# A change to a kernel

A Trainium2 kernel in Tile. Each change is traced through the code before it is run; then its result is given, and at the end why.

## The inputs

From the reference program:

~~~python
D_MODEL = 1024
BATCH = 1
SEQ = 256
DEPTH = 1
HEAD_DIM = 64
HEADS_DIFF = 4
HEADS_MOBA = 8
N_HEADS_TOTAL = HEADS_DIFF + HEADS_MOBA
DIFF_WIDTH = HEADS_DIFF * 2 * HEAD_DIM
MOBA_WIDTH = HEADS_MOBA * HEAD_DIM
MIX_WIDTH = DIFF_WIDTH + MOBA_WIDTH
IN_PROJ_WIDTH = 3 * MIX_WIDTH
DIFF_Q_BLOCK = 128
MOBA_BLOCK = 256
MOBA_TOPK = 3
MOBA_Q_CHUNK = 16
NUM_BUCKETS = 32
MAX_DISTANCE = 2048
N_GROUPS = 4
EXPERTS_PER_GROUP = 8
N_EXPERTS = N_GROUPS * EXPERTS_PER_GROUP
EXPERTS_PER_TOKEN = 2
EXPERT_HIDDEN = 256
DISPATCH_CHUNK = 256
RMS_EPS = 1e-6
NEG_INF = -1e30
DEPTH_2 = 2
N_A = DEPTH_2 // 2
N_B = DEPTH_2 - N_A
EXPAND = 2
D_INNER = EXPAND * D_MODEL
SSM_HEAD_DIM = 64
SSM_HEADS = D_INNER // SSM_HEAD_DIM
HEADS_PER_GROUP = SSM_HEADS // N_GROUPS
D_STATE = 128
CONV_K = 4
CONV_DIM = D_INNER + 2 * N_GROUPS * D_STATE
IN_PROJ_DIM = 2 * D_INNER + 2 * N_GROUPS * D_STATE + SSM_HEADS
CHUNK = 128
DT_MIN = 0.001
DT_MAX = 0.1
SB_HEAD_DIM = 64
SB_BLOCK = 128
def setup_inputs(seed=0):
    out = dict(first_inputs(seed))
    for name, value in second_inputs(seed + 1).items():
        if name != "x":
            out[name + "_2"] = value
    return out
def setup_inputs(seed=0):
    import zlib
    import numpy as np
    out = dict(_drawn_inputs(seed))
    spreads = {}
    factors = {'lambda_q1': 8.0,
     'moba_q_g': 3.306,
     'moba_k_g': 3.092,
     'm_conv_b_2': 6.623,
     'm_D_2': 2.779,
     'kv_norm_2': 4.254,
     'k_norm_2': 8.0,
     's_norm_2': 4.474,
     'q_norm_2': 8.0,
     'ple_norm_2': 6.426}
    for name, (base, spread) in spreads.items():
        noise = np.random.default_rng([zlib.crc32(name.encode()), seed]).standard_normal(out[name].shape)
        drawn = base * np.exp(spread * noise) if base else spread * noise
        out[name] = __import__('jax').numpy.asarray(drawn.astype(out[name].dtype))
    for name, factor in factors.items():
        out[name] = (out[name] * factor).astype(out[name].dtype)
    return out
~~~

## The kernel

This version passes the check below. Parts that the changes do not touch are left out, as marked.

~~~python
import math
from contextlib import ExitStack
from itertools import islice
import concourse.bass as bass
import concourse.tile as tile
from concourse import mybir
from concourse._compat import with_exitstack
F = mybir.dt.float32
R = mybir.dt.float32r
BF = mybir.dt.bfloat16
I32 = mybir.dt.int32
AF = mybir.ActivationFunctionType
OP = mybir.AluOpType
AX = mybir.AxisListType
PSUM = bass.MemoryType.PSUM
DRAM = bass.MemoryType.DRAM
ENG = mybir.EngineType
P = 128
SEQ = 256
D = 1024
EPS = 1e-6
NEG = -1e30
NE = 32
CAP = 32
SM = {}
# ... lines 26 to 31 left out
SMW = _at
CS = {}
# ... lines 34 to 38 left out
CSW = _at
W386 = 386
NKEEP = 4
NMORE = 5
NREST = 1
NHALF = 3
NHALF_C = 4
LAG = 2
CUT = 42
TURNS = (10, 12)
DELAY = 3
WARM = 8
START = (4,0,3)
POOL_HALVES = (86, 92, 94, 96, 98, 100) + tuple(range(9, 56, 4))
TAIL = (8, 3, 3, 2, 1, 3, 2, 3, 2, 6)
MOE_END = 16 + 96 + 2
def merge(*parts):
    live = [[g, n, 0] for g, n in parts]
    while live:
        live.sort(key=lambda a: a[2] / a[1])
        a = live[0]
        a[2] += 1
        try:
            next(a[0])
        except StopIteration:
            live.remove(a)
def run(*gens):
    for g in gens:
        for _ in g:
            pass
def seq(*gens):
    for g in gens:
        yield from g
class Ring:
    def __init__(self, nc, specs, last):
        self.nc, self.specs, self.last = nc, specs, last
        self.pools, self.free = {}, {}
        self.tiles, self.where, self.issued, self.used, self.ended = {}, {}, 0, 0, 0
    def add(self, name, pool, slots, bufs=None, once=False):
        self.pools[name] = (pool, bufs or slots, once)
        self.free[name] = self.free.get(name, 0) + slots
        self.fill()
    def fill(self):
        while self.issued < len(self.specs):
            i = self.issued
            names = [n for n in self.pools if self.free[n] and (n == "w" or i < self.last)]
            if not names:
                return
            name = names[0]
            pool, bufs, _ = self.pools[name]
            t = pool.tile([P, 2048], F, name=f"w{i}", tag=name, bufs=bufs)
# ... lines 90 to 94 left out
    def take(self):
        t = self.tiles.pop(self.used)
        self.used += 1
        return t
    def issue(self):
        name = self.where[self.ended]
        if not self.pools[name][2]:
            self.free[name] += 1
        self.ended += 1
        self.fill()
class Halves:
    def __init__(self, tiles):
        self.tiles = tiles
    def __getitem__(self, key):
        k = key[1]
        if isinstance(k, slice):
            return self.tiles[k.start // 4][key[0], :, key[2], key[3]]
        return self.tiles[k // 4][key[0], k % 4, key[2], key[3]]
class Dense:
    def __init__(self, nc, ring, pool, bufs, plan):
        self.nc, self.ring, self.pool, self.bufs, self.plan, self.n = nc, ring, pool, bufs, plan, 0
        self.ready, self.left, self.cur, self.half, self.behind, self.after = [], 0, None, 0, None, None
        self.pieces, self.extra = None, None
    def allow(self, units):
        self.left += 2 * units
    def refill(self):
# ... lines 121 to 125 left out
        w = self.cur[:, self.half * 1024:(self.half + 1) * 1024]
        if self.extra is not None and self.n % (self.bufs + 1) == self.bufs:
            wh, wl = self.extra[:, 0], self.extra[:, 1]
        else:
            wh = self.pool.tile([P, 2, 512], R, name="wh", tag="wh", bufs=self.bufs)
            wl = self.pool.tile([P, 2, 512], R, name="wl", tag="wl", bufs=self.bufs)
# ... lines 132 to 140 left out
        if self.pieces:
            for j, early in enumerate(self.pieces):
                i = nc.vector.tensor_tensor(wl[:, j, :], w[:, 512 * j:512 * j + 512], wh[:, j, :].bitcast(F), op=OP.subtract)
                self.after(i, early)
# ... lines 145 to 149 left out
        else:
            nc.gpsimd.tensor_tensor(wl.rearrange("p a b -> p (a b)"), w, whf.bitcast(F), op=OP.subtract)
        self.ready.append((wh, wl))
        self.left -= 1
        self.half += 1
# ... lines 155 to 157 left out
    def pop(self):
        if not self.ready:
            self.refill()
        return self.ready.pop(0)
@with_exitstack
def tile_network(ctx, tc, A, out, dbg=None):
    nc = tc.nc
    dbg = dbg or {}
    pers = ctx.enter_context(tc.tile_pool(name="pers", bufs=1))
    ringp = ctx.enter_context(tc.tile_pool(name="ringp", bufs=1, reuse_waits="tile"))
    small = ctx.enter_context(tc.tile_pool(name="small", bufs=4))
    phM = ExitStack()
    ringx = phM.enter_context(tc.tile_pool(name="ringx", bufs=1, reuse_waits="tile"))
    psum = ctx.enter_context(tc.tile_pool(name="psum", bufs=1, space=PSUM))
    phP = ExitStack()
    banks = [phP.enter_context(tc.tile_pool(name="banksA", bufs=1, space=PSUM, reuse_waits="tile"))]
    nosync = mybir.DependencyInfo(mybir.DependencyClass.NoSync, mybir.DependencyReason.DATA)
    latest = {}
    def mm(o, lhsT, rhs, **kw):
        i = nc.tensor.matmul(o, lhsT, rhs, **kw)
        key = o.tensor.name
        if key in latest:
            tc.add_manual_dep(i.ins, latest[key], nosync, reason="order within a bank")
        latest[key] = i.ins.name
        return i
    def after(late, early):
        tc.add_manual_dep(late.ins, early.ins.name, nosync, reason="order")
    def ps(tag, bufs, pool=psum):
        return pool.tile([P, 512], F, name=tag, tag=tag, bufs=bufs)
    def ps_dn():
        return ps("dn", 3, banks[0])
    def ps_at():
        return ps("at", 2, banks[0])
    def ps_tp():
        return ps("tp", 2)
    def ps_pv():
        return ps("pv", 1)
    def pool(stack, name, side="left"):
        return stack.enter_context(tc.tile_pool(name=name, bufs=1, side=side, reuse_waits="tile"))
    def dump(name, ap):
        if name in dbg:
            nc.sync.dma_start(dbg[name], ap)
# ... lines 200 to 205 left out
    x = pers.tile([P, 2, D], F, name="x")
    cst = pers.tile([P, CSW], F, name="cst")
    sm = pers.tile([P, SMW], F, name="sm")
    idg = pers.tile([P, 184], F, name="idg")
    ident, gcs = idg[:, 0:P], idg[:, P:184]
    def C(n):
        return cst[:, CS[n][0]:CS[n][1]]
    def S(n, j=0, w=1):
        return sm[:, SM[n][0] + j:SM[n][0] + j + w]
# ... lines 215 to 223 left out
    first = ringx.tile([P, 2, D], F, name="first", tag="wt", bufs=2)
    u1 = Halves([ringx.tile([P, 4, 2, SEQ], R, name=f"u1{i}", tag="wu", bufs=2) for i in range(2)])
# ... lines 226 to 231 left out
    oh = work.tile([33, 384], F, name="oh", tag="wt", bufs=2)
    nc.sync.dma_start(oh, A["oh"])
    lamv = work.tile([P, 4, 64], F, name="lamv", tag="e", bufs=3)
    nc.sync.dma_start(lamv.rearrange("p a b -> p (a b)"),
                      bass.AP(tensor=A["lam"].tensor, offset=A["lam"].offset, ap=[[0, P], [1, 256]]))
    nc.sync.dma_start(cst, A["cst"])
    ring.add("w", ringp, NKEEP - 3, NKEEP)
    ring.add("wx", ringx, NMORE)
    mhalf = pers.tile([P, 1], F, name="mhalf")
    nc.vector.memset(mhalf, -0.5)
    def keep_warm(n, behind, bank=None):
        pz = bank or ps_tp()
        for _ in range(n):
            i = nc.tensor.matmul(pz[0:1, 0:SEQ], mhalf, mhalf.to_broadcast([P, SEQ]), start=True, stop=True)
            if behind:
                tc.add_manual_dep(i.ins, behind, nosync, reason="order")
            behind = i.ins.name
        return i
    def rsqrt(ss, n, inv):
        v = small.tile([P, n], F, name="rs_v", tag=f"rs_v{n}")
        nc.vector.tensor_scalar(v, ss, inv, EPS, op0=OP.mult, op1=OP.add)
        r = small.tile([P, n], F, name="rs_r", tag=f"rs_r{n}", bufs=6 if n == 1 else 4)
        nc.gpsimd.tensor_tensor(r, v, mhalf.to_broadcast([P, n]), op=OP.pow)
        return r
    def row_scale(tok, junk, behind):
        ss = small.tile([P, 1], F, name="ss", tag="ss")
        after(nc.scalar.activation(junk, x[:, tok, :], AF.Square, accum_out=ss), behind)
        return rsqrt(ss, 1, 1.0 / D)
    waiting = {}
    def feed(t, c, outs, src=None):
        if t == 0:
            waiting[c] = [ps_tp(), ps_tp()]
        pts = waiting[c]
        if src is None:
            src = x[:, t, 512 * c:512 * c + 512]
        for b in range(4):
            i = nc.tensor.transpose(pts[b // 2][:, b % 2 * SEQ + t * P:b % 2 * SEQ + t * P + P],
                                    src[:, b * P:(b + 1) * P], ident)
        latest["turned"] = i.ins.name
        if t == 0:
            return None
        for j, dst in outs:
            for b in range(4):
                k = 4 * c + b
                p2 = pts[b // 2][:, b % 2 * SEQ:b % 2 * SEQ + SEQ]
                hi = dst[:, k, 0, :]
                i = nc.scalar.activation(hi, p2, AF.Copy, scale=gain_of(j, k))
                i2 = nc.vector.scalar_tensor_tensor(dst[:, k, 1, :], p2, gain_of(j, k), hi.bitcast(F), op0=OP.mult,
                                                    op1=OP.subtract)
        return i, i2
    def gain_of(j, k):
        return gcs[:, 8 * j + k:8 * j + k + 1]
    def new_sums():
        return small.tile([P, 4], F, name="s4", tag="s4", bufs=2)
    def squares(t, c, junk, sums, scale=1.0 / 32):
        cs = slice(512 * c, 512 * c + 512)
        nc.scalar.activation(junk, x[:, t, cs], AF.Square, scale=scale, accum_out=sums[:, 2 * t + c:2 * t + c + 1])
    def scale_of(t, r, sums, eps=EPS):
        v_ = small.tile([P, 1], F, name="v_", tag="v_")
        i = nc.vector.tensor_scalar(v_, sums[:, 2 * t + 1:2 * t + 2], sums[:, 2 * t:2 * t + 1], eps, op0=OP.add,
                                    op1=OP.add)
        nc.gpsimd.tensor_tensor(r, v_, mhalf, op=OP.pow)
        return i
    later, latest_sums = [], []
    def tick():
        for a in later:
            a[0] -= 1
        for a in [a for a in later if a[0] <= 0]:
            later.remove(a)
            a[1]()
    def nat(dense, xT, groups, evac, bank=ps_dn, by_token=False):
        for group in groups:
            acc = [bank(), bank()]
            for ui, (c, kb) in enumerate(group):
                halves_ = []
                order = ((0, 0), (1, 0), (0, 1), (1, 1)) if by_token else ((0, 0), (0, 1), (1, 0), (1, 1))
                for at, (hf, tok) in enumerate(order):
                    if len(halves_) <= hf:
                        halves_.append(dense.pop())
                    wh, wl = halves_[hf]
                    ends = ui == len(group) - 1 and hf == 1
                    for k in range(2):
                        kk = kb + 2 * hf + k
                        xh = xT[:, kk, 0, tok * P:(tok + 1) * P]
                        xl = xT[:, kk, 1, tok * P:(tok + 1) * P]
                        mm(acc[tok], xh, wh[:, k, :], start=ui + hf + k == 0, stop=False)
                        mm(acc[tok], xh, wl[:, k, :], start=False, stop=False)
                        mm(acc[tok], xl, wh[:, k, :], start=False, stop=ends and k == 1)
                        yield
                    if ends:
                        evac(tok, c, acc[tok])
                    if at % 2:
                        tick()
                        if not by_token:
                            dense.refill()
                        elif at == 3:
                            dense.refill()
                            dense.refill()
    def trans(dense, xT, evac):
        acc = [ps_dn(), ps_dn()]
        for h4 in range(4):
            wh, wl = dense.pop()
            for fp in range(2):
                for k in range(2):
                    kk = 2 * h4 + k
                    for f in range(2):
                        fs = slice((2 * fp + f) * P, (2 * fp + f + 1) * P)
                        o = acc[fp][:, f * SEQ:(f + 1) * SEQ]
                        mm(o, wh[:, k, fs], xT[:, kk, 0, :], start=kk == 0 and f == 0, stop=False, skip_group_check=True)
                        mm(o, wh[:, k, fs], xT[:, kk, 1, :], start=False, stop=False, skip_group_check=True)
                        mm(o, wl[:, k, fs], xT[:, kk, 0, :], start=False, stop=kk == 7, skip_group_check=True)
                    yield
                if h4 == 3:
                    evac(fp, acc[fp].rearrange("p (f t) -> p f t", f=2))
            tick()
            dense.refill()
    def add_into_x(tok, c, acc):
        xs_ = x[:, tok, c * 512:(c + 1) * 512]
        return nc.vector.tensor_tensor(xs_, xs_, acc, op=OP.add)
    def head_norm(p, acc, rtok, gain, dst, tok, kb, back=False):
        sq = p.tile([P, 512], F, name="sq", tag="sq", bufs=2) if p else sqs_[tok]
        nc.scalar.activation(sq, acc, AF.Square, scale=rtok)
        s8 = small.tile([P, 8], F, name="s8", tag="s8")
        sums8 = nc.vector.tensor_reduce(s8, sq.rearrange("p (h d) -> p h d", h=8), axis=AX.X, op=OP.add)
        r = rsqrt(s8, 8, 1.0 / 64)
        def scaled():
            i = nc.vector.scalar_tensor_tensor(sq.rearrange("p (h d) -> p h d", h=8),
                                               acc.rearrange("p (h d) -> p h d", h=8), rtok,
                                               r[:, :, None].to_broadcast([P, 8, 64]), op0=OP.mult, op1=OP.mult)
            after(i, latest_sums[0])
        latest_sums[:] = [sums8]
        later.append([1, scaled])
        def turned():
            pt = ps_tp()
            for b in range(4):
                nc.tensor.transpose(pt[:, b * P:(b + 1) * P], sq[:, b * P:(b + 1) * P], ident)
            p4 = pt.rearrange("p (b t) -> p b t", b=4)
            nc.scalar.activation(dst[:, kb:kb + 4, tok * P:(tok + 1) * P], p4[:, :, ::-1] if back else p4, AF.Copy,
                                 scale=gain)
        later.append([DELAY, turned])
    dense = Dense(nc, ring, whl, NHALF - 1, ())
    dense.extra = ringx.tile([P, 2, 2, 512], R, name="whl", tag="wn", bufs=1)
    dense.allow(16)
    keep_warm(START[0], None, ps_pv())
    dense.refill()
    for c in range(2):
        for t in range(2):
            last = feed(t, c, [(0, u1)])
            if c == 0 and START[1 + t]:
                keep_warm(START[1 + t], latest["turned"], ps_pv())
        dense.refill()
    r1 = [row_scale(t, first[:, 0, :], last[0]) for t in range(2)]
    ring.add("wt", ringx, 2)
    gcol = pers.tile([P, 4], F, name="gcol")
    qT = {}
    qk = ringx.tile([P, 2, 4, SEQ], F, name="qk", tag="wq", bufs=1)
    qT["qd"], qT["kd"] = qk[:, 0], qk[:, 1]
    for n in ("qm", "km"):
        qT[n] = work.tile([P, 4, SEQ], F, name=n)
    vb = ringx.tile([P, 2, 1024], F, name="vb", tag="wv", bufs=1)
    vd = vb[:, 0, :].rearrange("p (t n) -> p t n", t=2)
    bias = [vb[:, 1, :].rearrange("p (h s) -> p h s", h=4)]
    wb = ringx.tile([P, 2048], F, name="wb", tag="ws", bufs=1)
    sqs_ = [wb[:, 512 * i:512 * i + 512] for i in range(2)]
    bias += [wb[:, 1024:2048].rearrange("p (h s) -> p h s", h=4), work.tile([P, 4, SEQ], F, name="bias2")]
    vm = work.tile([P, 2, 512], F, name="vm")
    yT = Halves([q.tile([P, 4, 2, SEQ], R, name=f"yT{i}", tag=f"pp{1 - i}") for i, q in enumerate((ppool, pp0))])
    def proj(names):
        for n in names:
            bank = ps_at if n == "qd" else ps_dn
            if n[0] == "v":
                dst = vd if n == "vd" else vm
                yield from nat(dense, u1, [[(0, 0), (0, 4)]],
                               lambda tok, c, acc: nc.scalar.activation(dst[:, tok, :], acc, AF.Copy, scale=r1[tok]),
                               bank, n == "vm")
            else:
                g = {"qd": gcol[:, 0:1], "kd": S("kg_d"), "qm": gcol[:, 1:2], "km": S("kg_m")}[n]
                yield from nat(dense, u1, [[(0, 0), (0, 4)]],
                               lambda tok, c, acc: head_norm(None, acc, r1[tok], g, qT[n], tok, 0, n[0] == "q"), bank,
                               n == "qm")
    exps, pairs = [], []
    def products(q, k, blk, both):
        pas = [ps_at() for _ in both]
        for cols, qs, ks in ((slice(0, P), slice(0, P), slice(0, P)), (slice(P, 384), slice(P, SEQ), slice(0, SEQ))):
            for pa, i in zip(pas, both):
                rows = slice(64 * i, 64 * i + 64)
                mm(pa[:, cols], q[rows, blk, qs], k[rows, blk, ks], start=True, stop=True)
        return pas
    def softmax(pa, b):
        e = work.tile([P, 384], F, name="e", tag="e", bufs=3)
        mx = small.tile([P, 2], F, name="mx", tag="mx")
        nc.vector.tensor_tensor_reduce(e[:, 0:P], pa[:, 0:P], b[:, P:SEQ], 1.0, -3e38, OP.add, OP.max, mx[:, 0:1])
        nc.vector.tensor_tensor_reduce(e[:, P:384], pa[:, P:384], b, 1.0, -3e38, OP.add, OP.max, mx[:, 1:2])
        nc.vector.tensor_scalar(mx, mx, -1.0, None, op0=OP.mult)
        sums = small.tile([P, 2], F, name="sums", tag="sums")
        exps.append(nc.scalar.activation(e[:, 0:P], e[:, 0:P], AF.Exp, bias=mx[:, 0:1], accum_out=sums[:, 0:1]))
        nc.scalar.activation(e[:, P:384], e[:, P:384], AF.Exp, bias=mx[:, 1:2], accum_out=sums[:, 1:2])
        ri = small.tile([P, 2], F, name="ri", tag="ri")
        nc.vector.reciprocal(ri, sums)
        return e, ri
    def scale_q(dst, src, r):
        nc.vector.tensor_scalar(dst[:, 0:P], src[:, 0:P], r[:, 0:1], None, op0=OP.mult)
        nc.vector.tensor_scalar(dst[:, P:384], src[:, P:384], r[:, 1:2], None, op0=OP.mult)
    def transposed(w):
        pt = ps_tp()
        for b in range(3):
            nc.tensor.transpose(pt[:, b * P:(b + 1) * P], w[:, b * P:(b + 1) * P], ident)
        wt = work.tile([P, 384], F, name="wt", tag="wt", bufs=2)
        nc.scalar.activation(wt, pt[:, 0:384], AF.Copy)
        return wt
    W = {}
    def diff_first(h):
        pas = products(qT["qd"], qT["kd"], h, (0, 1))
        e0, r0 = softmax(pas[0], bias[0][:, h, :])
        yield
        e1, r1_ = softmax(pas[1], bias[0][:, h, :])
        nl = small.tile([P, 2], F, name="nl", tag="nl")
        nc.vector.tensor_scalar(nl, r1_, nlam, None, op0=OP.mult)
        scale_q(e0, e0, r0)
        nc.vector.scalar_tensor_tensor(e0[:, 0:P], e1[:, 0:P], nl[:, 0:1], e0[:, 0:P], op0=OP.mult, op1=OP.add)
        nc.vector.scalar_tensor_tensor(e0[:, P:384], e1[:, P:384], nl[:, 1:2], e0[:, P:384], op0=OP.mult, op1=OP.add)
        W[h] = e0
    def forward(b, acc):
        two = [yT[:, b, i, slice(0, SEQ)].rearrange("p (t s) -> p t s", t=2) for i in range(2)]
        return two[0], two[1], acc[:, 0:SEQ].rearrange("p (t s) -> p t s", t=2)[:, :, ::-1]
    def diff_second(h):
        wt = transposed(W.pop(h))
        yield
        pv = ps_pv()
        vh = vd[:, :, h * P:(h + 1) * P]
        mm(pv[:, 0:P], wt[:, 0:P], vh[:, 0, :], start=True, stop=True)
        mm(pv[:, P:SEQ], wt[:, P:SEQ], vh[:, 0, :], start=True, stop=False)
        mm(pv[:, P:SEQ], wt[:, SEQ:384], vh[:, 1, :], start=False, stop=True)
        s2 = small.tile([P, 2], F, name="s2", tag="s2")
        o = work.tile([P, SEQ], F, name="o", tag="o", bufs=1)
        nc.scalar.activation(o[:, 0:P], pv[:, 0:P], AF.Square, accum_out=s2[:, 0:1])
        nc.scalar.activation(o[:, P:SEQ], pv[:, P:SEQ], AF.Square, accum_out=s2[:, 1:2])
        r = rsqrt(s2, 2, 1.0 / 128)
        yield
        nc.vector.tensor_tensor(o.rearrange("p (t d) -> p t d", t=2), pv[:, 0:SEQ].rearrange("p (t d) -> p t d", t=2),
                                r[:, :, None].to_broadcast([P, 2, P]), op=OP.mult)
        yield
        yield
        pt = ps_tp()
        for t in range(2):
            nc.tensor.transpose(pt[:, t * P:(t + 1) * P], o[:, t * P:(t + 1) * P], ident)
        yh, yl, yin = forward(h, pt)
        nc.scalar.activation(yh, yin, AF.Copy, scale=gcol[:, 3:4])
        nc.vector.scalar_tensor_tensor(yl, yin, gcol[:, 3:4], yh.bitcast(F), op0=OP.mult, op1=OP.subtract)
    def diff_all():
        for h in range(5):
            if h < 4:
                yield from diff_first(h)
                yield
            if h > 0:
                yield from diff_second(h - 1)
                yield
    def moba_first(h):
        if h % 2 == 0:
            pairs[:] = products(qT["qm"], qT["km"], h // 2, (0, 1))
        e, r = softmax(pairs[h % 2], bias[1 + h // 4][:, h % 4, :])
        scale_q(e, e, r)
        W[h] = e
        yield
    def pv_pair(pv, wt, i, v):
        rows = slice(64 * i, 64 * i + 64)
        nc.tensor.matmul(pv[rows, 0:SEQ], v[:, 0, :], wt[:, 0:SEQ], start=True, stop=False, skip_group_check=True)
        nc.tensor.matmul(pv[rows, P:SEQ], v[:, 1, :], wt[:, SEQ:384], start=False, stop=True, skip_group_check=True)
    def moba_all():
        pv = None
        for h in range(9):
            if h < 8:
                yield from moba_first(h)
                if h == 3:
                    ring.add("ws", ringx, 1)
            if h > 0:
                j = h - 1
                wt = transposed(W.pop(j))
                yield
                if j % 2 == 0:
                    pv = ps_pv()
                pv_pair(pv, wt, j % 2, vm[:, :, j * 64:(j + 1) * 64])
                if j % 2:
                    b = 4 + j // 2
                    yh, yl, yin = forward(b, pv)
                    nc.scalar.activation(yh, yin, AF.Copy)
                    nc.vector.tensor_tensor(yl, yin, yh.bitcast(F), op=OP.subtract)
                yield
    run(proj(["kd"]))
    dramp = phA.enter_context(tc.tile_pool(name="dramA", bufs=1, space=DRAM))
    pl = ps_at()
    mm(pl[0:12, 0:384], sm[0:33, SM["rb"][0]:SM["rb"][1]], oh, start=True, stop=True)
    lrow = work.tile([12, 384], F, name="lrow", tag="wt", bufs=2)
    nc.scalar.activation(lrow, pl[0:12, 0:384], AF.Copy)
    ldram = dramp.tile([12, 384], F, name="ldram")
    nc.gpsimd.dma_start(ldram, lrow)
    def load_bias(i):
        nc.sync.dma_start(bias[i], bass.AP(tensor=ldram.tensor, offset=ldram.offset + i * 4 * 384,
                                           ap=[[1, P], [384, 4], [1, SEQ]]))
    for i in range(3):
        load_bias(i)
    lp = work.tile([P, 2, 64], F, name="lp", tag="o", bufs=1)
    nc.vector.tensor_tensor(lp, lamv[:, 0:4:2, :], lamv[:, 1:4:2, :], op=OP.mult)
    ls2 = small.tile([P, 2], F, name="ls2", tag="ls2")
    nc.vector.tensor_reduce(ls2, lp, axis=AX.X, op=OP.add)
    le2 = small.tile([P, 2], F, name="le2", tag="le2")
    nc.scalar.activation(le2, ls2, AF.Exp)
    nlam = pers.tile([P, 1], F, name="nlam")
    lam_init = 0.8 - 0.6 * math.exp(-0.3 * 0)
    nc.vector.scalar_tensor_tensor(nlam, le2[:, 1:2], -lam_init, le2[:, 0:1], op0=OP.add, op1=OP.subtract)
    nc.vector.tensor_scalar(gcol[:, 0:1], S("qg_d"), 0.125, None, op0=OP.mult)
    nc.vector.tensor_scalar(gcol[:, 1:2], S("qg_m"), 0.125, None, op0=OP.mult)
    nc.vector.tensor_scalar(gcol[:, 2:3], S("qg_s"), 0.125, None, op0=OP.mult)
    nc.vector.tensor_scalar(gcol[:, 3:4], S("sub"), 1.0 - lam_init, None, op0=OP.mult)
    run(proj(["qd", "vd"]))
    merge((proj(["km", "qm", "vm"]), 48), (diff_all(), 32))
    dense.extra = None
    ring.add("wn", ringx, 1)
    ring.add("wq", ringx, 1)
    ring.add("wv", ringx, 1)
    ring.add("wu", ringx, 2)
    merge((nat(dense, yT, [[(0, 0)], [(1, 0)]], add_into_x), 16), (moba_all(), 24))
    ring.add("pp1", ppool, 1, once=True)
    phA.close()
    phB = ExitStack()
    ra = pool(phB, "workR")
    ring.add("xo", ra, 1, once=True)
    xTr = ra.tile([P, 8, SEQ], F, name="xTr", tag="xt", bufs=1)
    rt = sm[:, SM["rt"][0]:SM["rt"][1]].rearrange("p (k n) -> p k n", k=8)
    for k in range(8):
        nc.vector.tensor_scalar(rt[:, k, :], rt[:, k, :], gain_of(5, k), None, op0=OP.mult)
    pr = ps_pv()
    lg = pr[:, 0:72].rearrange("p (t n) -> p t n", t=2)
    r2 = [ra.tile([P, 1], F, name=f"r2{t}") for t in range(2)]
    sums = new_sums()
    cnt_b = ra.tile([P, 2 * P], BF, name="cnt_b", tag="dw", bufs=1)
    nc.scalar.activation(cnt_b, cst[:, CS["le"][0]:CS["one"][1]], AF.Copy)
    def add_and_square(t, c, acc):
        add_into_x(t, c, acc)
        squares(t, c, ra.tile([P, 512], F, name="junk", tag="oe", bufs=1), sums)
    def turn(t, c):
        if t == 0:
            waiting[c] = [ps_tp(), ps_tp()]
        for b in range(4):
            nc.tensor.transpose(waiting[c][b // 2][:, b % 2 * SEQ + t * P:b % 2 * SEQ + t * P + P],
                                x[:, t, (4 * c + b) * P:(4 * c + b + 1) * P], ident)
        if t == 0:
            return
        for b2 in range(2):
            k = 4 * c + 2 * b2
            p2 = waiting[c][b2].rearrange("p (b t) -> p b t", b=2)
            if b2:
                nc.vector.tensor_copy(xTr[:, k:k + 2, :], p2)
            else:
                nc.scalar.activation(xTr[:, k:k + 2, :], p2, AF.Copy)
    def logits(t, c):
        for k in range(4 * c, 4 * c + 4):
            mm(lg[:, t, :], xTr[:, k, t * P:(t + 1) * P], rt[:, k, :], start=k + t == 0, stop=k == 7,
               skip_group_check=True)
    for i, _ in enumerate(nat(dense, yT, [[(0, 4)], [(1, 4)]], add_and_square)):
        if i in TURNS:
            turn(TURNS.index(i), 0)
    turn(0, 1)
    logits(0, 0)
    turn(1, 1)
    logits(1, 0)
    logits(0, 1)
    logits(1, 1)
    dump("x1", x)
    for t in range(2):
        scale_of(t, r2[t], sums)
    phR.close()
    phP.close()
    phP = ExitStack()
    banks[0] = phP.enter_context(tc.tile_pool(name="banksB", bufs=1, space=PSUM, reuse_waits="tile"))
    sums_of = [[ps(f"acc{t}{c}", 1, banks[0]) for c in range(2)] for t in range(2)]
    def ps_gx():
        return ps("gx", 1, banks[0])
    mw = pool(phB, "workB")
    ring.add("pp0", pp0, 1, once=True)
    ring.add("xr", mw, NREST)
    ring.add("xt", ra, 1, once=True)
    keep_warm(WARM, latest[pr.tensor.name])
    gl, el = lg[:, :, 0:4], lg[:, :, 4:36].rearrange("p t (g e) -> p t g e", g=4)
    ones_f = C("one")
    def rt_tile(shape, name):
        return ra.tile([P] + shape, F, name=name, tag=name)
# ... lines 619 to 634 left out
    def new_disp():
        return ra.tile([P, 2, 4, CAP], F, name="disp", tag="disp", bufs=1)
# ... lines 637 to 639 left out
    before = C("before").rearrange("p (e f) -> p e f", e=8)
# ... lines 641 to 649 left out
    asg = ra.tile([P, 2, 32], BF, name="asg")
# ... lines 651 to 658 left out
    def dispatch(g):
        for t in range(2):
            i = nc.vector.tensor_tensor(disp[g][:, t], C("i1")[:, None, :].to_broadcast([P, 4, CAP]),
                                        pos[:, t, 4 * g:4 * g + 4, None].to_broadcast([P, 4, CAP]), op=OP.is_equal)
        return i
# ... lines 664 to 669 left out
    over = ra.tile([P, 1], I32, name="over")
    nc.vector.tensor_scalar(over, cmax, float(CAP), None, op0=OP.is_gt)
    oh1, oh2 = rt_tile([2, 8], "oh1"), rt_tile([2, 8], "oh2")
    after(nc.vector.tensor_scalar(oh1, rank, 0.0, None, op0=OP.is_equal), d0)
    after(nc.vector.tensor_scalar(oh2, rank, 1.0, None, op0=OP.is_equal), d0)
    wo1, wo2 = rt_tile([2, 8], "wo1"), rt_tile([2, 8], "wo2")
    m1, m2 = rt_tile([2], "m1"), rt_tile([2], "m2")
    after(nc.vector.tensor_reduce(m1, e8, axis=AX.X, op=OP.max), d0)
# ... lines 678 to 685 left out
    for t in range(2):
        exps.append(nc.scalar.activation(dm[:, t:t + 1], dm[:, t:t + 1], AF.Exp, scale=r2[t]))
    w1 = rt_tile([2], "w1")
    nc.vector.scalar_tensor_tensor(w1, dm, 1.0, sg, op0=OP.add, op1=OP.mult)
# ... lines 690 to 699 left out
    def overflow():
        flag = nc.values_load(over[0:1, 0:1], min_val=0, max_val=1)
        with tc.If(flag > 0):
            xTr = ra.tile([P, 8, SEQ], F, name="oxTr", tag="xt", bufs=1)
            for t in range(2):
                xn = mw.tile([P, D], F, name="oxn", tag="xg", bufs=1)
# ... lines 706 to 712 left out
            with tc.For_i(0, 8, 1) as gv:
                for e4 in range(4):
                    wdn = ra.tile([P, 2, 2, 512], F, name="owdn", tag="xo", bufs=1)
# ... lines 716 to 719 left out
                    for k2 in range(4):
                        wgu = mw.tile([P, 2, 512], F, name="owgu", tag="xg", bufs=1)
                        nc.gpsimd.dma_start(wgu, A["wgu"][bass.ds(gv, 1), 2 * k2:2 * k2 + 2, :, e4 * 512:(e4 + 1) * 512]
                                          .rearrange("o k p n -> p (o k) n"))
                        for t in range(2):
                            for k in range(2):
                                mm(pgs[t], xTr[:, 2 * k2 + k, t * P:(t + 1) * P], wgu[:, k, :],
                                   start=k2 + k == 0, stop=k2 == 3 and k == 1)
                    wc = rt_tile([2, 32], "wc")
                    w2c = rt_tile([2], "w2c")
# ... lines 730 to 733 left out
                    for t in range(2):
                        pg_ = pgs[t]
                        sl = mw.tile([P, 256], F, name="osl", tag="sl", bufs=1)
# ... lines 737 to 741 left out
                        hT = mw.tile([P, 2, P], F, name="ohT", tag="hT", bufs=1)
                        nc.scalar.activation(hT, pt[:, 0:SEQ].rearrange("p (k t) -> p k t", k=2), AF.Copy)
                        for c in range(2):
# ... lines 745 to 747 left out
                            oe = ra.tile([P, 512], F, name="ooe", tag="oe", bufs=1)
                            nc.scalar.activation(oe, po, AF.Copy, scale=w2c[:, t:t + 1])
                            mm(sums_of[t][c], ident, oe, start=False, stop=False, skip_group_check=True)
    def combine_T(g):
        dw = ra.tile([P, 2, 4, CAP], F, name="dw", tag="dw", bufs=1)
        nc.vector.tensor_tensor(dw, disp[g],
                                we[:, :, 4 * g:4 * g + 4, None].to_broadcast([P, 2, 4, CAP]), op=OP.mult)
        pt = ps_tp()
        for t in range(2):
            nc.tensor.transpose(pt[:, t * P:(t + 1) * P], dw[:, t].rearrange("p e c -> p (e c)"), ident)
        cmb = mw.tile([P, 2, P], F, name="cmb", tag="cmb", bufs=1)
        nc.vector.tensor_scalar(cmb.rearrange("p t s -> p (t s)"), pt[:, 0:SEQ], 0.0, None, op0=OP.is_gt)
        sw = small.tile([P, 1], F, name="sw", tag="sw")
        nc.vector.tensor_reduce(sw, pt[:, 0:SEQ], axis=AX.X, op=OP.add)
        return cmb, sw
    def gather(g, j, xg):
        cut = 2 if g == 0 else 4
        pgs = [ps_gx()]
        if g == 0:
            pgs.append(ps_tp())
        for b in range(4):
            pg_ = pgs[b // cut]
# ... lines 770 to 780 left out
    def slot_scale(g):
        pt = ps_tp()
        for t in range(2):
            mm(pt[:, 0:1], disp[g][:, t].rearrange("p e c -> p (e c)"), r2[t], start=t == 0, stop=t == 1)
        rs = small.tile([P, 1], F, name="rs", tag="rs")
        nc.vector.tensor_copy(rs, pt[:, 0:1])
        return rs
    def new_xg():
        return mw.tile([P, 8, P], F, name="xg", tag="xg", bufs=1)
    pp, pT = [], []
    def load_pT(i):
        pT.append(mw.tile([P, 2, SEQ], F, name="pT", tag="pT", bufs=1))
        nc.gpsimd.dma_start(pT[i], A["pT"][:, i])
    def ple_proj(i):
        pp.append((pp0, ppool)[i].tile([P, 2, D], F, name=f"pp{i}", tag=f"pp{i}"))
        w = ring.take().rearrange("p (k n) -> p k n", k=2)
        for t in range(2):
            for c in range(2):
                pp_ = ps_gx()
                for k in range(2):
                    mm(pp_, pT[i][:, k, t * P:(t + 1) * P], w[:, k, c * 512:(c + 1) * 512], start=k == 0, stop=k == 1)
                nc.scalar.activation(pp[i][:, t, c * 512:(c + 1) * 512], pp_, AF.Copy, scale=0.5)
        ring.issue()
# ... lines 804 to 806 left out
    def in_turn(i):
        if "experts" in latest:
            after(i, latest["experts"])
        latest["experts"] = i
        return i
    def warm(g, j):
        if g == 7 and TAIL[j]:
            latest["experts"] = keep_warm(TAIL[j], latest["experts"].ins.name, ps_gx())
    def next_xg(g):
        if g == 7:
            return xg
        disp.append(new_disp())
        dispatch(g + 1)
        t = new_xg()
        for j in range(2):
            gather(g + 1, j, t)
        return t
# ... lines 824 to 826 left out
    for g in range(8):
        pgu = ps_pv()
        for k in range(8):
            if g == 0 and k == 2:
                gather(0, 1, xg)
            w = ring.take()
# ... lines 833 to 840 left out
        sl = mw.tile([P, 256], F, name="sl", tag="sl", bufs=1)
# ... lines 842 to 850 left out
        hT = mw.tile([P, 2, P], F, name="hT", tag="hT", bufs=1)
        nc.vector.tensor_copy(hT, pt[:, 0:SEQ].rearrange("p (k t) -> p k t", k=2))
        for c in range(2):
# ... lines 854 to 862 left out
            oe = ra.tile([P, 512], F, name="oe", tag="oe", bufs=1)
            nc.scalar.activation(oe, po, AF.Copy, scale=sw)
            for t in range(2):
# ... lines 866 to 868 left out
                if g == 7:
                    added = add_into_x(t, c, sums_of[t][c])
                    squares(t, c, xg[:, 0:4, :].rearrange("p a b -> p (a b)"), sums)
            if c:
                warm(g, 9)
            if g != 1 and c == 0:
                xg = next_xg(g)
        if g == 1:
# ... lines 877 to 891 left out
    banks[0] = phP.enter_context(tc.tile_pool(name="banksC", bufs=1, space=PSUM, reuse_waits="tile"))
    dump("x2", x)
    whl = pool(ctx, "whlC")
    dense = Dense(nc, ring, whl, NHALF_C, POOL_HALVES)
    dense.after = after
    dense.allow(len(specs) - ring.used)
    phC, phT = ExitStack(), ExitStack()
    uw = pool(ctx, "halves")
    cw = pool(phC, "workC")
    tw = pool(phT, "tmpC", "right")
    def halves(name):
        return Halves([uw.tile([P, 4, 2, SEQ], R, name=f"{name}{i}", tag=f"u{i}", bufs=1) for i in range(2)])
    u = halves("uC")
    rC = [small.tile([P, 1], F, name="rC", tag="rC") for _ in range(2)]
    for t in range(2):
        summed = scale_of(t, rC[t], sums)
    dense.pieces = [added, summed]
    dense.refill()
    for c in range(2):
        xn = [tw.tile([P, 512], F, name="xn", tag="xn", bufs=4) for _ in range(2)]
# ... lines 912 to 916 left out
    for _ in range(NHALF_C - 3):
        dense.refill()
    dense.behind = None
    def time_steps():
        wdh = tw.tile([P, 8, 32], R, name="wdh")
        wdl = tw.tile([P, 8, 32], R, name="wdl")
# ... lines 923 to 930 left out
        dta, dtr, dtu, dtl, dtd = (tw.tile([32, SEQ], F, name=n) for n in ("dta", "dtr", "dtu", "dtl", "dtd"))
# ... lines 932 to 939 left out
        ea = small.tile([32, 1], F, name="ea", tag="ea")
# ... lines 941 to 944 left out
        def turned():
            pt = ps_tp()
            for t in range(2):
                nc.tensor.transpose(pt[:, 32 * t:32 * t + 32], dts[:, t * P:(t + 1) * P], ident[0:32, 0:32])
                nc.tensor.transpose(pt[:, 64 + 32 * t:96 + 32 * t], acum[:, t * P:(t + 1) * P], ident[0:32, 0:32])
            nc.vector.tensor_copy(dtn, pt[:, 0:64].rearrange("p (t h) -> p t h", t=2))
            nc.vector.tensor_copy(acn, pt[:, 64:128].rearrange("p (t h) -> p t h", t=2))
        later.append([6, turned])
    dts = cw.tile([32, SEQ], F, name="dts")
    acum = cw.tile([32, SEQ], F, name="acum")
    dramc = phC.enter_context(tc.tile_pool(name="dramC", bufs=1, space=DRAM))
    adram = dramc.tile([32, SEQ], F, name="adram")
    dtn = cw.tile([P, 2, 32], F, name="dtn")
    acn = cw.tile([P, 2, 32], F, name="acn")
    cwh = cw.tile([P, 136], F, name="cwh")
    nc.vector.tensor_scalar(cwh[:, 0:120], sm[:, SM["cw"][0]:SM["cb"][1]], 0.5, None, op0=OP.mult)
    nc.vector.tensor_scalar(cwh[:, 120:136], sm[:, SM["yg"][0]:SM["yg"][1]], 0.5, None, op0=OP.mult)
    raws = [cw.tile([P, 2, 3 + SEQ], F, name=f"raw{i}") for i in range(2)]
    for r_ in raws:
        nc.vector.memset(r_[:, :, 0:3], 0.0)
    BT = cw.tile([P, 4, SEQ], F, name="BT")
    CT = cw.tile([P, 4, SEQ], F, name="CT")
    xsT, szT, yTg, rg = {}, {}, {}, {}
    def conv(blk, dst):
        def evac(fp, acc):
            raw = raws[fp]
            nc.scalar.activation(raw[:, :, 3:3 + SEQ], acc, AF.Copy)
            v = cw.tile([P, 2, SEQ], F, name="cv", tag="cv", bufs=2)
# ... lines 973 to 979 left out
            th = cw.tile([P, 2, SEQ], F, name="th", tag="th", bufs=2)
# ... lines 981 to 983 left out
    def gate_z(dst):
        def evac(fp, acc):
            th = cw.tile([P, 2, SEQ], F, name="th", tag="th", bufs=2)
            nc.scalar.activation(th, acc, AF.Tanh, scale=0.5)
            nc.vector.scalar_tensor_tensor(dst[:, 2 * fp:2 * fp + 2, :], th, 1.0, acc, op0=OP.add, op1=OP.mult)
        return evac
    def xz(g):
        xsT[g] = cw.tile([P, 4, SEQ], F, name="xsT", tag="xsT", bufs=2)
        yield from trans(dense, u, conv(8 + 4 * g, xsT[g]))
        szT[g] = cw.tile([P, 4, SEQ], F, name="szT", tag="szT", bufs=2)
        yield from trans(dense, u, gate_z(szT[g]))
    mask = cst[:, CS["le"][0]:CS["le2"][1]]
    def ssd(g):
# ... lines 997 to 999 left out
        cbm = sw.tile([P, 384], F, name="cbm", tag="cbm", bufs=2)
        nc.vector.tensor_tensor(cbm, pa[:, 0:384], mask, op=OP.mult)
        yield
        xdt = sw.tile([P, 2, 512], F, name="xdt", tag="xdt", bufs=2)
# ... lines 1004 to 1011 left out
        yT_ = sw.tile([P, 4, 2, SEQ], R, name="yTg", tag="yTg", bufs=2)
        M, eb = {}, {}
        def first(b):
            if b % 2 == 0:
                eb[0] = sw.tile([P, 4, SEQ], F, name="eb", tag="eb", bufs=3)
                nc.sync.dma_start(eb[0], bass.AP(tensor=adram.tensor, offset=adram.offset + (8 * g + 2 * b) * SEQ,
                                                 ap=[[0, P], [SEQ, 4], [1, SEQ]]))
            e = sw.tile([P, 2, 384], F, name="eM", tag="eM", bufs=2)
# ... lines 1020 to 1027 left out
        sqs = sw.tile([P, SEQ], F, name="sqs", tag="sqs", bufs=2)
        def second(b):
# ... lines 1030 to 1033 left out
            y = sw.tile([P, SEQ], F, name="y", tag="y", bufs=2)
            nc.vector.scalar_tensor_tensor(y, xsT[g][:, b, :], S("dsk", 4 * g + b), py[:, 0:SEQ], op0=OP.mult, op1=OP.add)
            nc.vector.tensor_tensor(y, y, szT[g][:, b, :], op=OP.mult)
            sq = sw.tile([P, SEQ], F, name="ysq", tag="ysq", bufs=2) if b else sqs
# ... lines 1038 to 1044 left out
        def sum_up():
            pss = ps_tp()
            for t in range(2):
                mm(pss[:, t:t + 1], sqs[:, t * P:(t + 1) * P], ones_f[:, 0:1], start=True, stop=True)
            rg[g] = rsqrt(pss[:, 0:2], 2, 0.25 / 512)
        for b in range(5):
# ... lines 1051 to 1053 left out
            if b > 0:
                second(b - 1)
                yield
        later.append([1, sum_up])
        yTg[g] = yT_
        yield
    def m_out(g, then=None):
        def evac(tok, c, acc):
            xs_ = x[:, tok, c * 512:(c + 1) * 512]
            nc.vector.scalar_tensor_tensor(xs_, acc, rg[g][:, tok:tok + 1], xs_, op0=OP.mult, op1=OP.add)
            if then:
                then(tok, c)
        yield from nat(dense, yTg[g], [[(0, 0)], [(1, 0)]], evac)
    run(trans(dense, u, conv(0, BT)))
    time_steps()
    phT.close()
    sw = pool(phC, "ssdC", "right")
    run(trans(dense, u, conv(4, CT)), xz(0))
    merge((xz(1), 32), (ssd(0), 12))
    merge((seq(xz(2), m_out(0)), 48), (ssd(1), 12))
    merge((seq(xz(3), m_out(1)), 48), (ssd(2), 12))
    merge((m_out(2), 16), (ssd(3), 12))
    up, sums = halves("uP"), new_sums()
    def to_ple0(tok, c):
        feed(tok, c, [(3, up)])
        squares(tok, c, cw.tile([P, 2, SEQ], F, name="cv", tag="cv", bufs=2).rearrange("p a b -> p (a b)"), sums, 1.0 / 16)
    run(m_out(3, to_ple0))
    phC.close()
    dump("h1", x)
    def ple(i, up, sums, then):
        hr = []
        for t in range(2):
            r = small.tile([P, 1], F, name="hr", tag="rC")
            scale_of(t, r, sums, 4 * EPS)
            hr.append(r)
        def evac_part(tok, cs, acc):
            th = dw_.tile([P, 512], F, name="pth", tag="pth", bufs=2)[:, 0:cs.stop - cs.start]
            nc.scalar.activation(th, acc, AF.Tanh, scale=hr[tok])
            nc.vector.scalar_tensor_tensor(th, th, 1.0, pp[i][:, tok, cs], op0=OP.add, op1=OP.mult)
            nc.vector.tensor_tensor(x[:, tok, cs], x[:, tok, cs], th, op=OP.add)
        def evac(tok, c, acc):
            evac_part(tok, slice(c * 512, (c + 1) * 512), acc)
            then(tok, c)
        if i == 0:
            yield from nat(dense, up, [[(0, 0), (0, 4)], [(1, 0), (1, 4)]], evac)
            return
        yield from nat(dense, up, [[(0, 0), (0, 4)]], evac)
        ws = []
        for tok, cs in ((0, slice(512, 1024)), (1, slice(512, 768)), (1, slice(768, 1024))):
            acc = ps_dn()[:, 0:cs.stop - cs.start]
            wc = slice(cs.start - 512, cs.stop - 512)
            for hf in range(4):
                if len(ws) <= hf:
                    ws.append(dense.pop())
                wh, wl = ws[hf]
                for k in range(2):
# ... lines 1110 to 1119 left out
    def junk():
        return dw_.tile([P, 512], F, name="junk", tag="junk", bufs=1)
    phD = ExitStack()
    dw_ = pool(phD, "workD")
    uk = dw_.tile([P, 8, 2, SEQ], R, name="uk", tag="uk", bufs=1)
    us = dw_.tile([P, 8, 2, SEQ], R, name="us")
    mneg = dw_.tile([P, W386], F, name="mneg", tag="junk", bufs=1)
    nc.sync.dma_start(mneg, A["mneg"])
    scm = dw_.tile([P, W386], F, name="scm")
    nc.sync.dma_start(scm, A["scm"])
    ident_r = dw_.tile([P, P], R, name="ident_r")
    nc.vector.tensor_copy(ident_r, ident)
    mneg_r = dw_.tile([P, W386], R, name="mneg_r")
    nc.vector.tensor_copy(mneg_r, mneg)
    sums_k = new_sums()
    def to_stick(tok, c):
        feed(tok, c, [(1, uk), (2, us)])
        squares(tok, c, junk(), sums_k)
    run(ple(0, up, sums, to_stick))
    ph0.close()
    dump("h2", x)
    rk = [small.tile([P, 1], F, name="rk", tag="rk") for t in range(2)]
# ... lines 1142 to 1144 left out
    for t in range(2):
        r = small.tile([P, 1], F, name="rkh", tag="rk")
        nc.vector.tensor_scalar(r, rk[t], 0.5, None, op0=OP.mult)
        rkh.append(r)
    sd = pool(phD, "stick", "right")
    kT = dw_.tile([P, 8, SEQ], F, name="kT")
    qT2 = dw_.tile([P, 8, SEQ], F, name="qT2")
    v = dw_.tile([P, 2, D], F, name="v")
    sgT = dw_.tile([P, 8, SEQ], F, name="sgT")
    rrow = dw_.tile([P, SEQ], F, name="rrow")
    pt = ps_tp()
    for t in range(2):
        diag = dw_.tile([P, P], F, name="diag", tag="diag", bufs=2)
# ... lines 1158 to 1161 left out
    def kchunk(c):
        yield from nat(dense, uk, [[(0, 0), (0, 4)]],
                       lambda tok, _, acc: head_norm(dw_, acc, rk[tok], S("kg_s"), kT, tok, 4 * c), ps_dn, c > 0)
    def qchunk(c):
        yield from nat(dense, us, [[(0, 0), (0, 4)]],
                       lambda tok, _, acc: head_norm(dw_, acc, rk[tok], gcol[:, 2:3], qT2, tok, 4 * c),
                       ps_dn if c else ps_at, c > 0)
    def vchunk(c):
        yield from nat(dense, uk, [[(0, 0), (0, 4)]],
                       lambda tok, _, acc: nc.scalar.activation(v[:, tok, c * 512:(c + 1) * 512], acc, AF.Copy,
                                                                scale=rk[tok]), ps_dn, c > 0)
    last_tanh = []
    def gchunk(c):
        def evac(fp, acc):
            gt = sgT[:, 4 * c + 2 * fp:4 * c + 2 * fp + 2, :]
            nc.vector.tensor_tensor(gt, acc, rrow[:, None, :].to_broadcast([P, 2, SEQ]), op=OP.mult)
            th = dw_.tile([P, 2, SEQ], F, name="gth", tag="pth", bufs=2)
            last_tanh.append(nc.scalar.activation(th, gt, AF.Tanh))
            nc.vector.scalar_tensor_tensor(gt, th, 1.0, gt, op0=OP.add, op1=OP.mult)
        yield from trans(dense, us, evac)
    WS = {}
    def act(*a, **kw):
        i = nc.scalar.activation(*a, **kw)
        tc.add_manual_dep(i.ins, tables.ins.name, nosync, reason="tables")
    def stick_first(h):
# ... lines 1187 to 1192 left out
        e = sd.tile([P, W386], F, name="se", tag="se", bufs=2)
# ... lines 1194 to 1196 left out
        sp = sd.tile([P, W386], F, name="sp", tag="sp", bufs=2)
        nc.vector.scalar_tensor_tensor(sp, z, 0.0, e, op0=OP.max, op1=OP.add)
        w = sd.tile([P, W386], F, name="swt_", tag="sw", bufs=LAG + 1)
        nc.vector.scalar_tensor_tensor(w, z, 0.0, e, op0=OP.min, op1=OP.subtract)
        cum = sd.tile([P, W386], F, name="cum", tag="cum", bufs=2)
# ... lines 1202 to 1205 left out
    def stick(c):
        wts = []
        for h in range(8 * c, 8 * c + 8 + LAG):
# ... lines 1209 to 1211 left out
            if h >= 8 * c + LAG:
                j = h - LAG
                w = WS.pop(j)
                pt = ps_tp()
                for b, at in enumerate((0, 129, 129 + P)):
                    nc.tensor.transpose(pt[:, b * P:(b + 1) * P], w[:, at:at + P], ident)
                wts.append(sd.tile([P, 384], F, name="swt", tag="swt", bufs=3))
                nc.scalar.activation(wts[-1], pt[:, 0:384], AF.Copy)
                yield
                if j % 2:
# ... lines 1222 to 1229 left out
                    o = sd.tile([P, SEQ], F, name="so", tag="so", bufs=2)
# ... lines 1231 to 1233 left out
                    yield
    run(kchunk(0), qchunk(0), gchunk(0), gchunk(1), vchunk(0))
    tables = nc.scalar.preload_act_table_set("natural_log_exp_and_others")
    for i in last_tanh:
        tc.add_manual_dep(tables.ins, i.ins.name, nosync, reason="tables")
    rest = seq(kchunk(1), qchunk(1), vchunk(1), nat(dense, oT, [[(0, 0)], [(1, 0)]], add_into_x))
    merge((islice(rest, CUT), CUT), (stick(0), 20))
    merge((rest, 64 - CUT), (stick(1), 20))
    up1 = dw_.tile([P, 8, 2, SEQ], R, name="up1", tag="uk", bufs=1)
    sums = new_sums()
    def to_ple1(tok, c, acc):
        add_into_x(tok, c, acc)
        feed(tok, c, [(4, up1)])
        squares(tok, c, junk(), sums, 1.0 / 16)
    run(nat(dense, oT, [[(0, 4)], [(1, 4)]], to_ple1))
    dump("h3", x)
    def store(tok, c):
        cs = slice(c * 512, (c + 1) * 512)
        nc.sync.dma_start(out[tok * P:(tok + 1) * P, cs], x[:, tok, cs])
    run(ple(1, up1, sums, store))
    phD.close()
    phP.close()
# ... lines 1256 to 1258 left out
    def put(n, a):
        c[:a.shape[0], CS[n][0]:CS[n][0] + a.shape[1]] = a
# ... lines 1261 to 1289 left out
def _layouts(a):
    import numpy as np
    def units(w):
        k, n = w.shape
        return w.reshape(k // 512, 4, P, n // 512, 512).transpose(3, 0, 2, 1, 4).reshape(-1, P, 2048)
    def rows_first(w):
        k, n = w.shape
        return w.reshape(k // 512, 4, P, n // 512, 512).transpose(0, 3, 2, 1, 4).reshape(-1, P, 2048)
    cat = np.concatenate
    L = {"x": a["x"][0], **_constants()}
# ... lines 1300 to 1311 left out
    def xz(g):
        return [units(xs[:, 512 * g:512 * g + 512]), units(z[:, 512 * g:512 * g + 512])]
# ... lines 1314 to 1324 left out
    def put(n, v):
        sm[:v.shape[0], SM[n][0]:SM[n][0] + v.shape[1]] = v
    for n, k in (("qg_d", "diff_q_g"), ("kg_d", "diff_k_g"), ("qg_m", "moba_q_g"), ("kg_m", "moba_k_g"),
                 ("qg_s", "q_norm_2"), ("kg_s", "k_norm_2")):
        put(n, np.tile(a[k].reshape(64), 2)[:, None])
# ... lines 1330 to 1343 left out
def _build(L, debug=()):
    import concourse.bacc as bacc
    nc = bacc.Bacc("TRN2", target_bir_lowering=False, num_devices=1)
    A = {n: nc.dram_tensor(f"in_{n}", v.shape, F, kind="ExternalInput").ap() for n, v in L.items()}
    wm = A["wm"].rearrange("(g k) p n -> g k p n", g=8)
    A["wgu"], A["wdn"] = wm[:, 0:8], wm[:, 8:12]
    out = nc.dram_tensor("out_0_dram", (SEQ, D), F, kind="ExternalOutput").ap()
    dbg = {n: nc.dram_tensor(f"dbg_{n}", s, F, kind="ExternalOutput").ap() for n, s in debug}
    with tile.TileContext(nc) as tc:
        tile_network(tc, A, out, dbg)
    return nc
def kernel(**inputs):
    import numpy as np
    from concourse.bass_utils import run_bass_kernel_spmd
    L = _layouts({n: np.asarray(v) for n, v in inputs.items()})
    nc = _build(L)
    r = run_bass_kernel_spmd(nc, [{f"in_{n}": v for n, v in L.items()}], core_ids=[0])
    return r.results[0]["out_0_dram"].reshape(1, SEQ, D)
~~~

## The check

Each version is built for the chip and then run in the instruction-level simulator with its race detector on. The run must end, and the outputs must be finite and agree with the reference within bounds. A version can fail by a data race, a semaphore race, a deadlock, NaN or inf, wrong values, a read of memory that it has not written, or a refusal by the build. The simulator fills memory that was never written with NaN and refuses most reads of bytes that still belong to an earlier tile. Tile gives a tile its slot at its first write; tiles of one tag take their slots in the order in which the code first writes them, while other ready work may be reordered; a deadlock over slots is found when the kernel is built.

## Change 1, to the kernel above

~~~diff
--- before.py
+++ after.py
@@ -484,7 +484,10 @@
                 yield from diff_first(h)
                 yield
             if h > 0:
-                yield from diff_second(h - 1)
+                for i, _ in enumerate(diff_second(h - 1)):
+                    if h == 4 and i == 3:
+                        run(moba_first(0))
+                    yield
                 yield
     def moba_first(h):
         if h % 2 == 0:
@@ -501,7 +504,8 @@
         pv = None
         for h in range(9):
             if h < 8:
-                yield from moba_first(h)
+                if h:
+                    yield from moba_first(h)
                 if h == 3:
                     ring.add("ws", ringx, 1)
             if h > 0:
@@ -550,7 +554,7 @@
     ring.add("wq", ringx, 1)
     ring.add("wv", ringx, 1)
     ring.add("wu", ringx, 2)
-    merge((nat(dense, yT, [[(0, 0)], [(1, 0)]], add_into_x), 16), (moba_all(), 24))
+    merge((nat(dense, yT, [[(0, 0)], [(1, 0)]], add_into_x), 16), (moba_all(), 23))
     ring.add("pp1", ppool, 1, once=True)
     phA.close()
     phB = ExitStack()
~~~

### Trace

1. Hunks in order.
 - `diff_all`: `diff_second(h - 1)` is driven by `enumerate`. At h == 4, i == 3 it runs `moba_first(0)`, which touches tag "at" (2 banks), `qT["qm"]`, `qT["km"]`, `bias[1]`, tag "e" (3 slots), small tags mx, sums and ri, `pairs` and `W[0]`.
 - `moba_all`: `moba_first(h)` is skipped for h == 0.
 - The last merge: weight 24 becomes 23.

2. Names and yields. `moba_first` is defined after `diff_all`, but `diff_all()` only runs later, in the merge, so the name resolves. `diff_second` yields once after `transposed`, once after `rsqrt`, and twice after writing `o`: four yields, i = 0..3. So i == 3 is reached exactly once. The new loop re-yields each one, so the total per call is unchanged.

3. Position of the early call within `diff_all`. h = 0 gives 2 yields (one inside `diff_first`, one after). h = 1, 2, 3 give 2 + 4 + 1 = 7 each, so 21. After h = 3 the count is 23. At h = 4 only `diff_second(3)` runs: i = 0, 1, 2, 3 fall in calls 24, 25, 26, 27. `run(moba_first(0))` therefore executes inside call 27 of `diff_all`.

4. How far is the projection by then? The merge is `(proj(["km", "qm", "vm"]), 48), (diff_all(), 32)`, and the smaller count/weight goes next. Call 27 of `diff_all` is made at ratio 26/32 = 0.8125. A projection count of 39 gives 39/48 = 0.8125, a tie. A count of 40 gives 0.8333, above 0.8125, so call 41 of the projection cannot precede call 27, whichever way the tie falls. The projection has made 39 or 40 calls.

5. When is `qT["km"]` complete? Each name yields 16 times: km 1–16, qm 17–32, vm 33–48. `turned` is queued with DELAY = 3. For km, both tokens are queued before the tick that closes its last unit. That tick leaves 2, qm's first leaves 1, and its second fires in call 25. km is written in time.

6. When is `qT["qm"]` complete? qm uses `by_token`, order (0,0), (1,0), (0,1), (1,1).
 - Token 0: evac at at = 1 of the last unit, tick to 2, at = 3 tick to 1, vm's first tick to 0. That tick follows yield 36, so it fires in call 37. Columns 0:128 are written in time.
 - Token 1: evac at at = 3, tick to 2. vm's at = 1 tick makes 1. vm's at = 3 tick makes 0, after yield 40, so it fires in call 41.
 `dst[:, kb:kb + 4, tok * P:(tok + 1) * P]` for tok = 1 is the only write of qm columns 128:256.

7. Does the early code read those columns? `products` has a second pass with `qs = slice(P, SEQ)` and issues `mm(pa[:, cols], q[rows, blk, qs], k[rows, blk, ks], ...)` with blk = 0, for both heads. It reads qm columns 128:256 of block 0 as the stationary operand. The write is traced at call 41 or later, after this read. Tracked dependencies follow the code order, so the later write is ordered behind the read; nothing makes the matmul wait for it. `work.tile([P, 4, SEQ], F, name=n)` is one tile per name, with no earlier writer of those columns. The read finds bytes this tile never received.

8. Correction check on the tick count: could another generator tick in between? Within this merge `tick()` is called only in `nat`, which only `proj` runs. Leftovers of earlier projections in `later` do not alter these entries' counters. The gap stands.

9. Remaining places. Tag "at": two banks taken for the pair, with `pairs[1]` read in `moba_first(1)`; km, qm, vm and the output projection use `ps_dn`, so no third "at" tile comes between. Tag "e": `W.pop(3)` and its transposes precede the new tile, and `W[0]` is popped at h = 1 of `moba_all`. `bias[1]` was loaded before the merge. The skipped h = 0 still lets `W.pop(0)` at h = 1 find its entry. Weight 23 matches one yield fewer. None of these fails.

10. Weighing: one fault, fixed by the generator counts and independent of the scheduler. The first score matmul of the second attention part reads half of its query block before any write. A read of unwritten memory should be met first; NaN in the scores would only be its consequence.

Verdict before the run: it reads memory that it has not written, or goes out of bounds (chance of passing: 4 in 100).

### Result

The version read memory that it had not written, or went out of bounds.

~~~text
RuntimeError: Attempt to read data for sbuf tensor qm_198 (id: 41) accessed memory that's uninitialized
~~~

## Trying a fix

Steps 6 and 7 of the trace found this fault: `sbuf tensor qm_198` in the message is the `qm` tile, whose columns 128:256 are written by `turned` in projection call 41. The inserted `h == 4 and i == 3` call runs `products` in call 27 of `diff_all`, after only 39 or 40. A repair must trace it later.

~~~diff
--- before.py
+++ after.py
@@ -485,9 +485,7 @@
                 yield
             if h > 0:
-                for i, _ in enumerate(diff_second(h - 1)):
-                    if h == 4 and i == 3:
-                        run(moba_first(0))
-                    yield
+                yield from diff_second(h - 1)
                 yield
+        run(moba_first(0))
     def moba_first(h):
         if h % 2 == 0:
~~~

`diff_all` yields 28 times, so the early head now runs in its call 29, made at 28/32 = 0.875. The projection has then made at least 42 of 48 calls, also on a tie, so call 41 has written the rest of `qm`. Both "at" banks stay held into `moba_first(1)`, but the projections between use "dn". `W[3]` is popped by then, and weight 23 still fits. The remaining risk is scheduling at slot level, which looks small. Chance of passing: 92 in 100.

The patched version passed the check.

The pass bears out that the later call emits the read after the last `qm` write; that weight 23 matches the yields of `moba_all` follows from counting them, not from the pass. The patched version was not run on a chip. Tracing the read later is one repair and not the only one, as "A repair must trace it later" would have it: emitting the last `qm` write before the read would also serve. The patch cures the fault, and gives up only the start inside `diff_second(3)`: the early head still begins before the projection ends. The forecast's "Both "at" banks stay held into `moba_first(1)`" is false: `pairs[0]` is last read in `moba_first(0)`, so only the bank of `pairs[1]` stays held.

## Why change 1 failed

The deciding rule is how Tile tracks accesses: a read waits only for writes that the code emitted before it, and a write emitted later is ordered behind the read. Before the change `moba_first(0)` ran in the next merge, after all of `proj`.

On a chip the result would be wrong too (not run): both heads of block 0 would score the second 128 tokens from leftover bytes, as the code's order shows.

The trace in hindsight. The forecast was right, and steps 4, 6 and 7 decided it. Step 10 is off in its wording: the first score matmul reads columns 0:128, written in call 37, and it is the second pass of step 7 that reads the unwritten half. The failing run got through the build, so step 9's tags "at" and "e" met no deadlock over slots at the early position; the values there it left untested. The patched version passed with the call two `diff_all` calls later, which supports the step's account of tags "at" and "e" and of `W` there, and not at call 27 itself.

To carry over. When a call is moved earlier into merged Python generators, count the calls at which each delayed closure (here `later` with `DELAY`) emits its write, for every token half, and compare them with the call that emits the moved read.
